# A change to a kernel

A Trainium2 kernel in raw Bass. Each change is traced through the code before it is run; then its result is given, and at the end why.

## The inputs

From the reference program:

~~~python
D_MODEL = 1024
BATCH = 1
SEQ = 256
DEPTH = 2
DEC_BATCH = 1
DEC_SEQ = 1024
PAST_LEN = 256
GRID_W = 64
N_EVEN = (DEPTH + 1) // 2
N_ODD = DEPTH // 2
A_WIDTH = D_MODEL // 2
A_GROUPS = 4
A_GROUP_DIM = A_WIDTH // A_GROUPS
CHUNK = 128
B_HEADS = 4
B_DK = (D_MODEL // 2) // B_HEADS
B_DV = (D_MODEL // 2) // B_HEADS
RET_CHUNK = 128
ROPE_BASE = 10000.0
ROPE_PAIRS_AXIS = B_DK // 4
POOL_WINDOWS = (2, 4, 8, 16)
POOL_GROUPS = len(POOL_WINDOWS)
POOL_DIM = D_MODEL // POOL_GROUPS
D_FF = 4 * D_MODEL
EPS = 1e-6
QK_W = B_HEADS * B_DK
V_W = B_HEADS * B_DV
IN_SPLITS = (A_WIDTH, 2 * A_WIDTH, 2 * A_WIDTH + QK_W, 2 * A_WIDTH + 2 * QK_W,
             2 * A_WIDTH + 2 * QK_W + V_W, 2 * A_WIDTH + 2 * QK_W + 2 * V_W)
IN_WIDTH = 2 * A_WIDTH + 2 * QK_W + 3 * V_W
OUT_WIDTH = A_WIDTH + V_W
kernel_name = "hybrid_gmlp_retention_pool_diffusion_step"
_drawn_inputs = setup_inputs
def setup_inputs(seed: int = 0) -> dict:
    key = jax.random.key(seed)
    ks = jax.random.split(key, 24)
    f32 = jnp.float32
    nrm = lambda k, shape, s: jax.random.normal(k, shape, f32) * s
    gammas = 1.0 - 2.0 ** (-5.0 - jnp.arange(B_HEADS, dtype=f32))
    decay_base = jnp.log(-jnp.log(gammas))
    return {
        "x_prompt": nrm(ks[0], (BATCH, SEQ, D_MODEL), 1.0),
        "x_sample": nrm(ks[1], (DEC_BATCH, DEC_SEQ, D_MODEL), 1.0),
        "state_ret": nrm(ks[2], (DEC_BATCH, N_EVEN, 2, B_HEADS, B_DK, B_DV), 0.5),
        "c": nrm(ks[3], (DEC_BATCH, D_MODEL), 1.0),
        "c_ctx": nrm(ks[4], (D_MODEL,), 1.0),
        "ada_w": nrm(ks[5], (DEPTH, D_MODEL, 6 * D_MODEL), 0.5 * D_MODEL ** -0.5),
        "ada_b": nrm(ks[6], (DEPTH, 6 * D_MODEL), 0.01),
        "norm_mix": 1.0 + nrm(ks[7], (DEPTH, D_MODEL), 0.05),
        "norm_mlp": 1.0 + nrm(ks[8], (DEPTH, D_MODEL), 0.05),
        "mlp_w1": nrm(ks[9], (DEPTH, D_MODEL, D_FF), D_MODEL ** -0.5),
        "mlp_w2": nrm(ks[10], (DEPTH, D_FF, D_MODEL), D_FF ** -0.5),
        "ev_w_in": nrm(ks[11], (N_EVEN, D_MODEL, IN_WIDTH), D_MODEL ** -0.5),
        "ev_w_s": nrm(ks[12], (N_EVEN, A_GROUPS, CHUNK, CHUNK), CHUNK ** -0.5),
        "ev_b_s": 1.0 + nrm(ks[13], (N_EVEN, A_GROUPS, CHUNK), 0.1),
        "ev_vnorm": 1.0 + nrm(ks[14], (N_EVEN, A_GROUPS, A_GROUP_DIM), 0.05),
        "ev_decay": decay_base[None, None, :] + nrm(ks[15], (N_EVEN, 2, B_HEADS), 0.1),
        "ev_w_out": nrm(ks[16], (N_EVEN, OUT_WIDTH, D_MODEL), OUT_WIDTH ** -0.5),
        "od_w_pool": nrm(ks[17], (N_ODD, POOL_GROUPS, POOL_DIM, POOL_DIM), POOL_DIM ** -0.5),
        "od_pool_scale": 1.0 + nrm(ks[18], (N_ODD, D_MODEL), 0.1),
        "final_norm": 1.0 + nrm(ks[19], (D_MODEL,), 0.05),
    }
def setup_inputs(seed=0):
    import zlib
    import numpy as np
    out = dict(_drawn_inputs(seed))
    spreads = {}
    factors = {'ev_b_s': 3.946,
     'ev_vnorm': 7.988,
     'state_ret': 2.749,
     'norm_mlp': 2.959,
     'od_pool_scale': 3.259}
    for name, (base, spread) in spreads.items():
        noise = np.random.default_rng([zlib.crc32(name.encode()), seed]).standard_normal(out[name].shape)
        drawn = base * np.exp(spread * noise) if base else spread * noise
        out[name] = __import__('jax').numpy.asarray(drawn.astype(out[name].dtype))
    for name, factor in factors.items():
        out[name] = (out[name] * factor).astype(out[name].dtype)
    return out
~~~

## The kernel

This version passes the check below. Parts that the changes do not touch are left out, as marked.

~~~python
import numpy as np
import concourse.bass as bass
from concourse import mybir
F32 = mybir.dt.float32
F32R = mybir.dt.float32r
ALU = mybir.AluOpType
ACT = mybir.ActivationFunctionType
P = 128
D = 1024
DT = D // P
SAMPLE, PROMPT = 1024, 256
T = SAMPLE + PROMPT
NT = T // P
NS = SAMPLE // P
HEADS = 4
HW = HEADS * P
F = 4096
UC = 256
# ... lines 19 to 25 left out
TB = [(0, 512, 1), (512, 512, 1), (1024, 256, 0)]
NTB = len(TB)
GRP = NTB * DT
GRID_W = 64
IN_UNITS = ([("v", i, 512 + i * UC, True) for i in range(2)] + [("q", 0, 1024, False)]
            + [("u", i, i * UC, False) for i in range(2)] + [("q", 1, 1024 + UC, False)]
            + [("k", i, 1536 + i * UC, False) for i in range(2)]
            + [("val", i, 2048 + i * UC, True) for i in range(2)] + [("gf", i, 2560 + i * UC, True) for i in range(2)]
            + [("gb", i, 3072 + i * UC, True) for i in range(2)])
# ... lines 35 to 37 left out
U_MLP = [U_OUT + N_OUT, U_OUT + N_OUT + 2 * NCH + 1]
U_POOL = U_MLP[1] - 1
IN_GROUPS = [NT if tok else NTB * HT for _, _, _, tok in IN_UNITS]
IN_CUM = [sum(IN_GROUPS[:i]) for i in range(N_IN + 1)]
ADA_BATCH = NMOD // NCH
# ... lines 43 to 72 left out
def after(eng, sem, n):
    if isinstance(n, int) and n <= 0:
        return
    eng.wait_ge(sem, n)
def build(nc, ctx, x_prompt, x_sample, state_ret, c, c_ctx, ada_w, ada_b, norm_mix, norm_mlp, mlp_w1, mlp_w2,
# ... lines 78 to 84 left out
    hH = at("hH", A_H, [P, DT, T], F32R)
    hL = at("hL", A_L, [P, DT, T], F32R)
    X = at("X", A_X, [P, DT, T])
# ... lines 88 to 99 left out
    xnT = at("xnT", A_H, [P, DT, T])
# ... lines 101 to 115 left out
    gate_st = at("gate_st", A_M, [P, NT, UC])
# ... lines 117 to 151 left out
    A_V = off[0]
    r_b = [at(f"relu{i}", A_V + 2 * i, [P, 512]) for i in range(3)]
    acc2 = [at("acc0", A_E + 15, [P, T]), at("acc1", A_V + 6, [P, T])]
# ... lines 155 to 160 left out
    S = [[at("SF0", A_AD, [P, HEADS, P]), at("SF1", A_AD + 2, [P, HEADS, P])],
         [at("SB0", A_M + 18, [P, HEADS, P]), at("SB1", A_V + 8, [P, HEADS, P])]]
    assert base + (A_V + 13) * KB <= nc.sbuf_usable_end, (base + (A_V + 13) * KB, nc.sbuf_usable_end)
    bank = [nc.alloc_psum_tensor(f"bank{i}", [P, 512], F32) for i in range(8)]
    ADA_BANK, WS_BANK = bank[7], bank[6]
    ADA_COL0 = 4 * DT
    x_dram = nc.dram_tensor("x_spill", [P, DT, T], F32, kind="Internal").ap()
    a_dram = nc.dram_tensor("a_spill", [2, P, HEADS, T], F32, kind="Internal").ap()
    s_dram = nc.dram_tensor("state_spill", [2, NT, P, HEADS * P], F32, kind="Internal").ap()
    g_dram = nc.dram_tensor("gate_spill", [4, P, NT, UC], F32, kind="Internal").ap()
# ... lines 171 to 180 left out
    def sem(name, n=None):
        return nc.alloc_semaphore(name) if n is None else [nc.alloc_semaphore(f"{name}{i}") for i in range(n)]
    const_in, ones_ok, x_loaded, ada0_in = sem("const_in"), sem("ones_ok"), sem("x_loaded", NTB), sem("ada0_in", 8)
    fill_ok, vec_mm, vec_ev, silu_ok = sem("fill_ok"), sem("vec_mm"), sem("vec_ev"), sem("silu_ok")
    dec_exp, dec_neg, dec_tab = sem("dec_exp"), sem("dec_neg"), sem("dec_tab")
    xt_mm, xt_ev, x_spilled, ada0_mm, mod_ok, gain_ok = (sem("xt_mm"), sem("xt_ev"), sem("x_spilled"), sem("ada0_mm"),
                                                         sem("mod_ok"), sem("gain_ok"))
    xn_v, row_ok, row_mm, a_shi, a_slo = sem("xn_v"), sem("row_ok"), sem("row_mm"), sem("a_shi"), sem("a_slo")
    w_raw, w_hi, w_lo, a_raw, a_mm = sem("w_raw"), sem("w_hi"), sem("w_lo"), sem("a_raw"), sem("a_mm")
    sq_mm = sem("sq_mm")
    sq_ok, sum_add, sum_mm, rms_ok, rstd_ok = sem("sq_ok"), sem("sum_add"), sem("sum_mm"), sem("rms_ok"), sem("rstd_ok")
    xn_ok, hs_ok, h_hi, h_lo = sem("xn_ok"), sem("hs_ok"), sem("h_hi"), sem("h_lo")
    in_mm, in_ev, ws_in, ws_mm, ws_ev = sem("in_mm"), sem("in_ev"), sem("ws_in"), sem("ws_mm"), sem("ws_ev")
    v_bn, v_stat, v_sd, v_rstd, v_norm = sem("v_bn"), sem("v_stat"), sem("v_sd"), sem("v_rstd"), sem("v_norm")
    sp_mm, t_ok, a_ok, a_hi, a_lo, a_spilled = (sem("sp_mm"), sem("t_ok"), sem("a_ok"), sem("a_hi"), sem("a_lo"),
                                                sem("a_spilled", 2))
    rope_in, swap_in, rot_s, rot_c, rot_ok, gate_out = (sem("rope_in"), sem("swap_in", 2), sem("rot_s"), sem("rot_c"),
                                                        sem("rot_ok"), sem("gate_out"))
    pos_in, tab_exp, tab_ok, state_in, zero_ok = sem("pos_in"), sem("tab_exp"), sem("tab_ok"), sem("state_in"), sem("zero_ok")
    s_out, s_back, a_pr, a_sum = sem("s_out", 2), sem("s_back", 2), sem("a_pr"), sem("a_sum")
    kt_mm, kx_ok, kv_mm, s_ok, new_out = sem("kt_mm"), sem("kx_ok"), sem("kv_mm"), sem("s_ok"), sem("new_out")
# ... lines 202 to 208 stand in the diff
                                              sem("mid_lo", 2))
    m2_mm, m2_ev = sem("m2_mm", 2), sem("m2_ev", 2)
    yn1_ok, yt_ok, yt_mm, yt_eva, yt_evv, y_done = (sem("yn1_ok"), sem("yt_ok"), sem("yt_mm"), sem("yt_eva"),
                                                    sem("yt_evv"), sem("y_done"))
    def cols(tb):
        t0, w, _ = TB[tb]
        return slice(t0, t0 + w)
    def pair_pass(out, w_hi_ap, w_lo_ap, m_hi_ap, m_lo_ap, first, last, weights_moving=False):
        if weights_moving:
# ... lines 218 to 220 left out
        for n, (a, b) in enumerate(terms):
            mm = nc.tensor.matmul(out, a, b, start=first and n == 0, stop=last and n == 2)
        return mm
    X_READY = [(xt_ev, 0), (out_ev, 0), (m2_ev[0], GRP * (NCH - 1)), (pool_ev, 0), (m2_ev[1], GRP * (NCH - 1))]
    TURN = {0: 0, 1: 1, 3: 2}
    def total_bank(q, tb):
        return (bank[6], bank[5], bank[4])[tb] if q in TURN else (bank[6], bank[0], bank[1])[tb]
# ... lines 228 to 231 left out
    def xn_done(tb, d):
        return ((xn_ok, xn_v)[d % 2], 4 * tb + d // 2 + 1)
    def xn_total(q):
        return 0 if q == 0 else GRP // 2 + GRP * (TURN[q] - 1)
    def slot_free(U):
# ... lines 237 to 240 left out
        if U <= U_MLP[0] + 1:
            return (out_mm, NTB * HT * (U - 2 - U_OUT + 1))
# ... lines 243 to 249 left out
    def _(sp):
# ... lines 251 to 263 left out
        def raw_mlp(l, ch, second):
            U = U_MLP[l] + 2 * ch + second
            if second:
                raw(U, w2_v[l][:, bass.ds(ch * HT, HT), :], HT)
            else:
                raw(U, w1_v[l][:, :, bass.ds(ch * UC, UC)])
        def ada_tile(n, l, col):
            after(sp, a_sum, n)
            sp.dma_start(ada_st[:, :, :], ada_v[l][:, :, bass.ds(col, P)]).then_inc(a_raw, 16)
# ... lines 273 to 278 stand in the diff
        raw_static(1)
        sp.wait_ge(xt_ev, GRP)
        sp.dma_start(x_dram, X[:, :, :]).then_inc(x_spilled, 16)
        def ada_l0(n):
            ada_tile(n, 0, (2 * DT + n) * P)
        for v in range(N_IN):
            is_u = IN_UNITS[v][0] == "u"
            n_ada = ADA_BATCH * ADA_IN_UNITS.get(v, 0)
            if v in ADA_IN_UNITS:
# ... lines 288 to 298 left out
            if is_u:
                for tb in range(NTB):
                    if tb > 0:
                        ada_l0(n_ada + tb)
                    for f in range(HT):
# ... lines 304 to 306 left out
                        sp.dma_start(a_dram[0][:, g, cols(tb)], gaH[i % 2][:, 0:w].bitcast(F32)).then_inc(a_spilled[i % 2], 16)
                        sp.wait_ge(a_lo, i + 1)
                        sp.dma_start(a_dram[1][:, g, cols(tb)], gaL[i % 2][:, 0:w].bitcast(F32)).then_inc(a_spilled[i % 2], 16)
# ... lines 310 to 315 left out
            if v == 10:
                sp.wait_ge(a_sum, ADA_IN)
                for d in range(2):
                    sp.dma_start(S[d][0][:, :, :], state_ret[0, 0, d].rearrange("h d e -> d h e")).then_inc(state_in, 16)
            for st in R_UNITS.get(v, ()):
                for d in range(2):
# ... lines 322 to 326 left out
                    else:
                        sp.wait_ge(s_ok, 2 * advances_before(st - 1) + d + 1)
                    sp.dma_start(s_dram[d][n], S[d][b][:, :, :].rearrange("p h e -> p (h e)")).then_inc(s_out[b], 16)
        sp.wait_ge(in_mm, IN_CUM[N_IN])
        sp.wait_ge(a_spilled[0], 16 * 2 * NTB * HT)
        sp.wait_ge(a_spilled[1], 16 * 2 * NTB * HT)
        sp.wait_ge(s_ok, 2 * len(ADVANCE))
        for d in range(2):
            sp.dma_start(new_state[0, 0, d].rearrange("h d e -> d h e"), S[d][NT % 2][:, :, :]).then_inc(new_out, 16)
# ... lines 336 to 370 stand in the diff
            for n in tiles[:1]:
                ada_l0(n)
            raw_static(U_OUT + 2 + u)
            for n in tiles[1:]:
                ada_l0(n)
        def mlp0_loads(ch, next0, next1):
            n0 = ADA_L0 + ADA_BATCH * ch
            col = ADA_BATCH * P * ch
            ada_tile(n0, 1, col)
            next0()
            ada_tile(n0 + 1, 1, col + P)
            ada_tile(n0 + 2, 1, col + 2 * P)
# ... lines 383 to 397 left out
    def _(act):
# ... lines 399 to 404 left out
        def square(q, i):
# ... lines 406 to 412 left out
            elif add is None:
                dst = acc2[q % 2][:, cols(t)]
# ... lines 415 to 417 left out
            nc.scalar.activation(dst, X[:, d, cols(t)], ACT.Square).then_inc(sq_ok, 1)
        def rms(q, tb):
# ... lines 420 to 423 left out
            nc.scalar.activation(acc2[q % 2][:, cols(tb)], total_bank(q, tb)[:, 0:TB[tb][1]], ACT.Sqrt, bias=eps_t[:, :],
                                 scale=1.0 / D).then_inc(rms_ok, 1)
        def apply_hi(q, tb):
            w, cond = TB[tb][1:]
            act.wait_ge(gain_ok, (1, 2, 0, 5)[q])
            for d in range(DT):
# ... lines 430 to 432 left out
                if q == 0:
                    act.wait_ge(hs_ok, i + 1)
                    nc.scalar.activation(hH[:, d, cols(tb)], hs_b[i % 2][:, 0:w], ACT.Copy).then_inc(h_hi, 1)
                else:
                    act.wait_ge(xn_ok, xn_total(q) + DT * tb + d + 1)
                    nc.scalar.activation(hH[:, d, cols(tb)], xn_b[i % 2][:, 0:w], ACT.Identity,
                                         scale=gain[q][:, d, cond:cond + 1], bias=shift(q, d, cond)).then_inc(h_hi, 1)
        act.dma_start(csm[:, :], small_const).then_inc(const_in, 16)
# ... lines 441 to 444 left out
        for r, v in vecs:
            act.dma_start(rows[r:r + v.shape[0], :], v).then_inc(const_in, 16)
        act.dma_start(ada_rows[0:2 * NMOD, :], ada_b.rearrange("l (k p) -> (l k) p", p=P)).then_inc(const_in, 16)
        act.dma_start(dec[:, :], ev_decay.rearrange("o a h -> o (a h)").to_broadcast([P, 8])).then_inc(const_in, 16)
        act.wait_ge(const_in, 16 * 10)
# ... lines 450 to 470 left out
        def swap_halves(hd):
            after(act, rot_ok, hd - 1)
            act.wait_ge(in_ev, IN_CUM[IN_UNITS.index(("qk"[hd // HEADS], hd % HEADS // HT, 1024 + P * (hd - hd % HT), False))] + HT + hd % HT + 1)
            for a, b in ((0, P // 2), (P // 2, 0)):
                act.dma_start(swap[hd % 2][a:a + P // 2, :], qk[b:b + P // 2, hd, 0:SAMPLE]).then_inc(swap_in[hd % 2], 16)
        G, gates = 0, 0
        for ui, (kind, half, _, tok) in enumerate(IN_UNITS):
            for g in range(IN_GROUPS[ui]):
# ... lines 479 to 487 left out
                act.wait_ge(in_mm, G + 1)
                if tok:
                    src = bank[G if ui == 0 and g < 8 else G % 4][:, 0:UC]
                    lo, hi = half * UC, (half + 1) * UC
                    if kind == "v":
                        ev = nc.scalar.activation(vtok[:, g, lo:hi], src, ACT.Gelu_apprx_tanh)
                    elif kind == "val":
                        if half == 0 and g == 0:
                            for s in a_spilled:
                                act.wait_ge(s, 16 * 2 * NTB * HT)
                        ev = nc.scalar.activation(val[:, g, lo:hi], src, ACT.Copy)
# ... lines 499 to 505 stand in the diff
                    w = TB[tb][1]
                    src = bank[G % 4][:, 0:w]
                    if kind == "u":
                        i = (half * NTB + tb) * HT + f
                        if i == 0:
                            act.wait_ge(ws_ev, 1)
                        after(act, a_ok, i - 1)
                        ev = nc.scalar.activation(ug[i % 2][:, 0:w], src, ACT.Gelu_apprx_tanh)
                    else:
                        if kind == "q" and half == 0 and g == 0:
                            act.wait_ge(x_spilled, 16)
                        hd = (HEADS if kind == "k" else 0) + HT * half + f
                        ev = nc.scalar.activation(qk[:, hd, cols(tb)], src, ACT.Copy,
                                                  scale=float(P) ** -0.5 if kind == "k" else 1.0)
                ev.then_inc(in_ev, 1)
                G += 1
                if kind in "qk" and tb == 1 and hd >= HT:
                    swap_halves(hd)
# ... lines 524 to 529 stand in the diff
                act.wait_ge(sp_mm, 2 * NTB * HT)
# ... lines 531 to 538 stand in the diff
            if 0 <= m < NT:
                act.wait_ge(bt_mm, m + 1)
                nc.scalar.activation(hH[:, HEADS:DT, m * P:(m + 1) * P],
                                     bank[6 + m % 2][:, :].rearrange("p (h i) -> p h i", h=HEADS), ACT.Copy).then_inc(b_hi, 1)
            n = k - 1
            if 0 <= n < NT:
                act.wait_ge(y_stat, n + 1)
                nc.scalar.activation(rmv[n % 2][:, :, 1], rmv[n % 2][:, :, 1], ACT.Sqrt, bias=eps_t[:, :]).then_inc(y_sd, 1)
            if 0 <= n < NT:
                act.wait_ge(y_nmr, n + 1)
# ... lines 549 to 564 left out
        def mlp(l, ch, first=False, last=False):
            q = 2 * l + 1
            U = U_MLP[l] + 2 * ch
            n0 = NTB * HT * ch
            def hidden_hi(g):
                act.wait_ge(sqr_ok[l], n0 + g + 1)
                if g == 0:
                    after(act, m2_mm[l], GRP * ch)
                act_ = nc.scalar.activation(midH[:, g % HT, cols(g // HT)], r_b[g % 3][:, 0:TB[g // HT][1]], ACT.Copy)
# ... lines 574 to 577 left out
            for g in range(NTB * HT):
                if first and g == 2:
                    apply_hi(q, 2)
                act.wait_ge(m1_mm[l], n0 + g + 1)
                after(act, mid_lo[l], n0 + g - 2)
# ... lines 583 to 589 left out
            if not (l == 1 and last):
                split_hi(U + 2, (m1_mm[l], NTB * HT * (ch + 1)), U_MLP[l] % 2)
            if last:
# ... lines 593 to 601 left out
        mlp(0, NCH - 1, last=True)
# ... lines 603 to 611 left out
        def pool_hi(n):
            d = POOL_TILES[n]
            act.wait_ge(pp, n + 1)
            for p0, t0, w, cond in segs:
                e = nc.scalar.activation(hH[:, d, t0:t0 + w], prow[n % 2][pool_dst(d)][:, p0:p0 + w], ACT.Copy)
# ... lines 617 to 633 left out
        mlp(1, NCH - 1, last=True)
# ... lines 635 to 638 left out
    def _(pool):
# ... lines 640 to 644 left out
        def add_square(q, i):
# ... lines 646 to 651 left out
            nc.gpsimd.tensor_tensor(acc2[q % 2][:, cols(t)], acc2[q % 2][:, cols(t)], sq_b[add % 2][:, 0:TB[t][1]], ALU.add).then_inc(sum_add, 1)
        def apply_xn(q, tb):
            pool.wait_ge(rstd_ok, NTB * q + tb + 1)
            for d in range(DT):
                i = GRP * TURN[q] + DT * tb + d
                after(pool, h_lo, i - 1)
                nc.gpsimd.tensor_tensor(xn_b[i % 2][:, 0:TB[tb][1]], X[:, d, cols(tb)], acc2[q % 2][:, cols(tb)],
                                        ALU.mult).then_inc(xn_ok, 1)
        def ada_product(n, pr):
            pool.wait_ge(a_raw, 16 * (n + 1))
            pool.wait_ge(silu_ok, 1)
            c0, c1 = (sc2[:, :, i].unsqueeze(2).to_broadcast([P, DT, P]) for i in range(2))
            nc.gpsimd.tensor_tensor(ada_pr[pr][:, :, :], ada_st[:, :, :], c0, ALU.mult).then_inc(a_pr, 1)
# ... lines 665 to 677 stand in the diff
            pool.wait_ge(swap_in[hd % 2], 32 * (hd // 2 + 1))
            nc.gpsimd.tensor_tensor(qk[:, hd, 0:SAMPLE], qk[:, hd, 0:SAMPLE], rope[:, 0, :], ALU.mult).then_inc(rot_c, 1)
        for ui, (kind, half, _, tok) in enumerate(IN_UNITS):
            split_lo(ui + 1)
            n_ada = ADA_BATCH * ADA_IN_UNITS.get(ui, 0)
            if ui in ADA_IN_UNITS and kind != "u":
                for j in range(ADA_BATCH):
                    ada_product(n_ada + j, 0)
            if kind == "u":
# ... lines 687 to 696 left out
            if kind in "qk" and ui > 2 or kind == "u" and half == 1:
                h0 = 0 if kind == "u" else (HEADS if kind == "k" else 0) + HT * half
# ... lines 699 to 705 left out
            if ui == 13:
                for d in range(2):
                    pool.wait_ge(s_ok, 2 * advances_before(NS - 1))
                    pool.wait_ge(s_out[0], 16 * NS)
                    nc.gpsimd.memset(S[d][NS % 2][:, :, :], 0.0).then_inc(zero_ok, 1)
        pool.wait_ge(tab_ok, 2)
        pool.wait_ge(in_mm, IN_CUM[N_IN])
        for k in range(NT + 2):
            if k < NT:
                after(pool, y_mm, 2 * (k - 1))
                for d in range(2):
                    nc.gpsimd.tensor_tensor(qd[k % 2][:, d, :, :], qk[:, 0:HEADS, k * P:(k + 1) * P], tab[:, 2 + d, :, :],
                                            ALU.mult).then_inc(qd_ok, 1)
            n = k - 2
            if n >= 0:
# ... lines 721 to 723 left out
                nc.gpsimd.tensor_tensor(y1, y1, gt[n % 2][:, 1, :, :].rearrange("p a n -> p (a n)"), ALU.mult).then_inc(gm_b, 1)
# ... lines 725 to 728 left out
        pool.wait_ge(y_mm, 2 * NT)
# ... lines 730 to 737 left out
        def mlp(l, ch, first=False, last=False):
# ... lines 739 to 747 left out
            if not (l == 1 and last):
# ... lines 749 to 751 left out
            if last:
# ... lines 753 to 757 left out
        mlp(0, NCH - 1, last=True)
# ... lines 759 to 764 left out
        pool.wait_ge(rstd_ok, NTB * 3)
        def pool_xn(n):
            d = POOL_TILES[n]
            after(pool, pp, n - 1)
            for p0, t0, w in segs:
                e = nc.gpsimd.tensor_tensor(prow[n % 2][0][:, p0:p0 + w], X[:, d, t0:t0 + w], acc2[0][:, t0:t0 + w], ALU.mult)
            e.then_inc(pxn, 1)
        def pool_lo(n):
            d = POOL_TILES[n]
            pool.wait_ge(p_hi, n + 1)
            for p0, t0, w in segs:
                e = nc.gpsimd.tensor_tensor(hL[:, d, t0:t0 + w], prow[n % 2][pool_dst(d)][:, p0:p0 + w],
                                            hH[:, d, t0:t0 + w].bitcast(F32), ALU.subtract)
# ... lines 778 to 788 left out
        mlp(1, NCH - 1, last=True)
    @block.vector
    def _(dve):
        V = nc.vector
        def rstd(q, tb):
            dve.wait_ge(rms_ok, NTB * q + tb + 1)
            V.reciprocal(acc2[q % 2][:, cols(tb)], acc2[q % 2][:, cols(tb)]).then_inc(rstd_ok, 1)
        def gains(q, dst=None):
            l, m = q // 2, q % 2
            v0 = (32 if m else 16) + DT * l
            V.scalar_tensor_tensor(out=gain[q][:, :, :], in0=mod[:, l, 3 * DT * m + DT:3 * DT * m + 2 * DT, :], scalar=1.0,
                                   in1=vec[:, v0:v0 + DT].unsqueeze(2).to_broadcast([P, DT, 2]),
                                   op0=ALU.add, op1=ALU.mult).then_inc(gain_ok, 1)
# ... lines 802 to 807 left out
        def apply(q, tb):
            w, cond = TB[tb][1:]
            def modulated(d):
                i = GRP * TURN[q] + DT * tb + d
                if q == 0:
                    dve.wait_ge(*xn_done(tb, d))
                    src = xnT[:, d, cols(tb)]
                else:
                    dve.wait_ge(xn_ok, xn_total(q) + DT * tb + d + 1)
                    src = xn_b[i % 2][:, 0:w]
                after(dve, h_lo, i - 1)
                V.tensor_scalar(hs_b[i % 2][:, 0:w], src, gain[q][:, d, cond:cond + 1], shift(q, d, cond),
                                ALU.mult, ALU.add).then_inc(hs_ok, 1)
            def lower(d):
# ... lines 822 to 824 left out
                V.tensor_tensor(hL[:, d, cols(tb)], hs_b[i % 2][:, 0:w], hH[:, d, cols(tb)].bitcast(F32),
                                ALU.subtract).then_inc(h_lo, 1)
            for d in range(DT):
                if q > 0 and tb == 0 and d in (3, 6):
                    rstd(q, d // 3)
# ... lines 830 to 835 left out
        def ada_reduce(n, j, pr, batch):
# ... lines 837 to 840 left out
            for i, src in enumerate((ada_pr[pr], ada_st)):
                dve.wait_ge(a_pr, 2 * n + i + 1)
                e = V.tensor_reduce(ada_sum[pr][:, j, i, :], src[:, :, :].rearrange("p k n -> p n k"), mybir.AxisListType.X,
# ... lines 844 to 852 left out
        def update(mm, n, ev, src, gate_ap, t, d, own):
# ... lines 854 to 856 left out
            V.scalar_tensor_tensor(out=X[:, d, cols(t)], in0=src[:, 0:TB[t][1]], scalar=gate_ap, in1=X[:, d, cols(t)],
                                   op0=ALU.mult, op1=ALU.add).then_inc(ev, 1)
# ... lines 859 to 861 left out
        V.tensor_scalar(ned[:, :], dec[:, :], -1.0, None, ALU.mult).then_inc(dec_neg, 1)
# ... lines 863 to 866 left out
        for i, (t, d) in enumerate(BY_BLOCK):
            dve.wait_ge(xt_mm, i + 1)
            V.tensor_copy(X[:, d, cols(t)], bank[i % 4][:, 0:TB[t][1]]).then_inc(xt_ev, 1)
        for tb in range(NTB):
            rstd(0, tb)
            dve.wait_ge(rstd_ok, tb + 1)
            for d in range(1, DT, 2):
                V.tensor_tensor(xnT[:, d, cols(tb)], X[:, d, cols(tb)], acc2[0][:, cols(tb)], ALU.mult).then_inc(xn_v, 1)
# ... lines 875 to 879 left out
        for tb in range(NTB):
# ... lines 881 to 886 left out
        for n in range(NT):
            dve.wait_ge(in_ev, IN_CUM[1] + n + 1)
# ... lines 889 to 898 left out
        for n in range(NT):
            for g in range(4):
                a, j = vtok[:, n, g * P:(g + 1) * P], 4 * n + g
                e = V.tensor_scalar(a, a, vmv[:, j, 0:1], vmv[:, j, 1:2], ALU.subtract, ALU.mult)
# ... lines 903 to 906 left out
        for half in range(HT):
            ui = 3 + half
            b = ADA_IN_UNITS[ui]
            for g6 in range(NTB * HT):
# ... lines 911 to 915 left out
                V.scalar_tensor_tensor(out=ga[i % 2][:, 0:w].rearrange("p (c i) -> p c i", **chunks),
# ... lines 917 to 919 left out
                                       op0=ALU.mult, op1=ALU.add).then_inc(t_ok, 1)
                dve.wait_ge(t_ok, i + 1)
                dve.wait_ge(in_ev, IN_CUM[ui] + g6 + 1)
                V.tensor_tensor(ga[i % 2][:, 0:w], ga[i % 2][:, 0:w], ug[i % 2][:, 0:w], ALU.mult).then_inc(a_ok, 1)
# ... lines 924 to 927 left out
        for hd in range(2 * HEADS):
            dve.wait_ge(swap_in[hd % 2], 32 * (hd // 2 + 1))
            V.tensor_tensor(swap[hd % 2][:, :], swap[hd % 2][:, :], rope[:, 1, :], ALU.mult).then_inc(rot_s, 1)
# ... lines 931 to 941 left out
        for j, st in enumerate(ADVANCE):
            for d in range(2):
                dve.wait_ge(kt_mm, 2 * j + d + 1)
                after(dve, kv_mm, 2 * (j - 2) + d + 1)
                V.tensor_tensor(kx[j % 2][:, d, :, :], bank[4 + d][:, :].rearrange("p (h e) -> p h e", h=HEADS),
                                kd[:, 4 * d:4 * d + 4].unsqueeze(2).to_broadcast([P, HEADS, P]), ALU.mult).then_inc(kx_ok, 1)
            for d in range(2):
                src, dst = S[d][st % 2], S[d][(st + 1) % 2]
                dve.wait_ge(kv_mm, 2 * j + d + 1)
                after(dve, s_ok, 2 * (j - 1) + d + 1)
                if st == NS:
                    dve.wait_ge(zero_ok, 2)
                after(dve, s_out[(st + 1) % 2], 16 * 2 * ((st + 1) // 2))
                for h in range(HEADS):
                    e = V.scalar_tensor_tensor(out=dst[:, h, :], in0=src[:, h, :], scalar=cd[:, 4 * d + h:4 * d + h + 1],
# ... lines 957 to 963 stand in the diff
                after(dve, y_mm, 2 * (k - 1))
                for d in range(2):
                    V.tensor_tensor(pt[k % 2][:, d, :, :], bank[k % 2][:, :].rearrange("p (h i) -> p h i", h=HEADS),
                                    tab[:, d, :, :], ALU.mult).then_inc(pt_ok, 1)
            m = k - 3
            if 0 <= m < NT:
                dve.wait_ge(b_hi, m + 1)
                V.tensor_tensor(hL[:, HEADS:DT, m * P:(m + 1) * P], bank[6 + m % 2][:, :].rearrange("p (h i) -> p h i", h=HEADS),
                                hH[:, HEADS:DT, m * P:(m + 1) * P].bitcast(F32), ALU.subtract).then_inc(b_lo, 1)
            m = k - 2
            if 0 <= m < NT:
# ... lines 975 to 977 left out
                V.tensor_tensor(y0, y0, gt[m % 2][:, 0, :, :].rearrange("p a n -> p (a n)"), ALU.mult).then_inc(gm_f, 1)
            n = k - 1
            if 0 <= n < NT:
                for d in range(2):
                    dve.wait_ge(y_mm, 2 * n + d + 1)
                    for h in range(HEADS):
                        e = V.bn_stats(rst[n % 2][:, HEADS * d + h, :], bank[2 + 2 * (n % 2) + d][:, h * P:(h + 1) * P])
                e.then_inc(y_bn, 1)
                dve.wait_ge(y_bn, n + 1)
                after(dve, yn_ok, 2 * (n - 1))
                for j in range(2 * HEADS):
                    e = V.bn_aggr(rmv[n % 2][:, j, :], rst[n % 2][:, j, :])
                e.then_inc(y_stat, 1)
                dve.wait_ge(y_sd, n + 1)
                V.reciprocal(rmv[n % 2][:, :, 1], rmv[n % 2][:, :, 1]).then_inc(y_rstd, 1)
# ... lines 993 to 1001 stand in the diff
            u, j = i // (NTB * HT), i % (NTB * HT) // 2
            if i % 2 == 1 and u < len(ADA_OUT_TILES) and j < len(ADA_OUT_TILES[u]):
                ada_reduce(ADA_OUT_TILES[u][j], j, 1, BATCHES_IN + u)
                if j == len(ADA_OUT_TILES[u]) - 1:
                    ada_halves(ADA_OUT_TILES[u][j], 1, BATCHES_IN + u, j + 1)
        dve.wait_ge(a_mm, BATCHES_L0)
        mods(0, 5 * DT, NMOD, ADA_COL0 + 4 * 3 * DT, 3)
        def mlp(l, ch, first=False, last=False):
            n0 = NTB * HT * ch
            n_ada = ADA_L0 + ADA_BATCH * ch
            def hidden_lo(g):
                dve.wait_ge(mid_hi[l], n0 + g + 1)
                w = TB[g // HT][1]
                V.tensor_tensor(midL[:, g % HT, cols(g // HT)], r_b[g % 3][:, 0:w],
                                midH[:, g % HT, cols(g // HT)].bitcast(F32), ALU.subtract).then_inc(mid_lo[l], 1)
# ... lines 1017 to 1020 left out
            for g in range(NTB * HT):
                if first and g == 2:
                    apply(2 * l + 1, 2)
                dve.wait_ge(relu_ok[l], n0 + g + 1)
                r = r_b[g % 3][:, 0:TB[g // HT][1]]
                V.tensor_tensor(r, r, r, ALU.mult).then_inc(sqr_ok[l], 1)
                if g > 0:
                    hidden_lo(g - 1)
                if l == 0 and g == (3 if first else 1):
                    ada_reduce(n_ada, 0, 1, BATCHES_L0 + ch)
            hidden_lo(NTB * HT - 1)
            for i, (t, d) in enumerate(BY_BLOCK):
                if l == 0 and i in (1, DT + 1):
                    j = 1 + i // DT
                    ada_reduce(n_ada + j, j, 1, BATCHES_L0 + ch)
                if l == 0 and i == DT + 4:
                    ada_halves(n_ada + ADA_BATCH - 1, 1, BATCHES_L0 + ch)
# ... lines 1038 to 1044 stand in the diff
        mlp(0, 0, first=True)
        with dve.Fori(1, NCH - 1) as ch:
            mlp(0, ch)
        mlp(0, NCH - 1, last=True)
        dve.wait_ge(a_mm, BATCHES_L0 + NCH)
        mods(1, 0, NMOD, 0, 4)
        gains(2)
        V.tensor_tensor(gpool[:, :, :], mod[:, 1, 2 * DT:3 * DT, :], vec[:, 56:56 + DT].unsqueeze(2).to_broadcast([P, DT, 2]),
                        ALU.mult).then_inc(gain_ok, 1)
        gains(3)
        dve.wait_ge(gain_ok, 5)
        def pooled(n):
            d = POOL_TILES[n]
# ... lines 1058 to 1068 left out
            for p0, w in ((PADW, SAMPLE), (SAMPLE + 3 * PADW, PROMPT)):
                for side, a in ((0, p0), (1, p0 + w - PADW)):
                    e = V.tensor_tensor(res[:, a:a + PADW], res[:, a:a + PADW], edges[:, g, side, :], ALU.mult)
            e.then_inc(pe_ok, 1)
            dve.wait_ge(pe_ok, n + 1)
            V.scalar_tensor_tensor(out=res[:, PADW:PW - PADW], in0=res[:, PADW:PW - PADW], scalar=1.0 / WINDOWS[g],
                                   in1=row[0][:, PADW:PW - PADW], op0=ALU.mult, op1=ALU.subtract).then_inc(pp, 1)
        def pool_updates(n):
            for i in range(PAIRS * n, PAIRS * (n + 1)):
                if i == GRP - NTB + 1:
                    rstd(3, 0)
                t, d = BY_POOL[i]
                update(pool_mm, i + 1, pool_ev, bank[i % 4], gpool[:, d, TB[t][2]:TB[t][2] + 1], t, d, None)
        pw_n = [0]
        dve.wait_ge(pz_ok, 1)
        for n in range(DT):
            pooled(n)
            if n >= 3 and n % 2 == 1:
                pool_updates(n // 2 - 1)
        pool_updates(DT // 2 - 1)
        mlp(1, 0, first=True)
# ... lines 1090 to 1097 stand in the diff
            dve.wait_ge(yt_mm, 2 * n + 2)
            V.tensor_copy(ytok[:, n, 512:1024], bank[(2 * n + 1) % 4][:, :]).then_inc(yt_evv, 1)
    @block.tensor
    def _(pe):
        def ada_total(batch, tiles, pr, col):
            pe.wait_ge(a_slo, batch + 1)
            for j in range(tiles):
                for i in range(2):
                    out = ADA_BANK[:, col(4 * j + 2 * i)]
                    nc.tensor.matmul(out, ada_sH[pr][:, j, i, :], ones_r[:, 0:2], start=True, stop=False)
                    mm = nc.tensor.matmul(out, ada_sL[pr][:, j, i, :], ones_r[:, 0:2], start=False, stop=True)
            mm.then_inc(a_mm, 1)
        def total(q, tb):
            need = 1 + max(a for (t, d), a in ADDS[q].items() if t == tb and a is not None)
            pe.wait_ge(sum_add, ADD_BASE[q] + need)
            nc.tensor.matmul(total_bank(q, tb)[:, 0:TB[tb][1]], ones[:, :], acc2[q % 2][:, cols(tb)], start=True, stop=True).then_inc(sum_mm, 1)
        pe.wait_ge(const_in, 16 * 10)
# ... lines 1115 to 1117 left out
        for tb in range(NTB):
            pe.wait_ge(x_loaded[tb], 16)
            n0 = TB[tb][0] // P
            for d in range(DT):
                i = DT * tb + d
                after(pe, xt_ev, i - 3)
                for n in range(TB[tb][1] // P):
                    mm = nc.tensor.transpose(bank[i % 4][:, n * P:(n + 1) * P], xtok[:, n0 + n, d * P:(d + 1) * P], ident)
# ... lines 1126 to 1162 left out
        G = 0
        pe.wait_ge(mod_ok, 1)
        for ui, (kind, half, _, tok) in enumerate(IN_UNITS):
            pe.wait_ge(w_lo, ui + 1)
            wH, wL = (r[ui % 2][:, :].rearrange("p (k n) -> p k n", k=DT) for r in (ringH, ringL))
            if ui == 0:
                for tb in range(NTB):
                    for k in range(DT):
                        pe.wait_ge(h_lo, DT * tb + k + 1)
                        for g in range(TB[tb][0] // P, (TB[tb][0] + TB[tb][1]) // P):
                            if k == 0:
                                after(pe, in_ev, g - 7)
                            ts = slice(g * P, (g + 1) * P)
                            mm = pair_pass(bank[g % 8][:, 0:UC], wH[:, k, :], wL[:, k, :], hH[:, k, ts], hL[:, k, ts],
# ... lines 1177 to 1179 left out
                G = IN_GROUPS[0]
            for g in range(0 if ui > 0 else G, IN_GROUPS[ui]):
                tb = (0 if g < 4 else 1 if g < 8 else 2) if tok else g // HT
                after(pe, in_ev, G - 3)
                for k in range(DT):
                    if tok:
                        ts = slice(g * P, (g + 1) * P)
                        mm = pair_pass(bank[G % 4][:, 0:UC], wH[:, k, :], wL[:, k, :], hH[:, k, ts], hL[:, k, ts],
                                       k == 0, k == DT - 1, weights_moving=True)
                    else:
                        fs = slice((g % HT) * P, (g % HT + 1) * P)
                        mm = pair_pass(bank[G % 4][:, 0:TB[tb][1]], wH[:, k, fs], wL[:, k, fs], hH[:, k, cols(tb)],
                                       hL[:, k, cols(tb)], k == 0, k == DT - 1)
                mm.then_inc(in_mm, 1)
                G += 1
                if kind == "u":
# ... lines 1196 to 1210 left out
            if ui - 1 in ADA_IN_UNITS:
                b = ADA_IN_UNITS[ui - 1]
                c0 = ADA_COL0 + 4 * ADA_BATCH * b
                ada_total(b, ADA_BATCH, 0, lambda i: slice(c0 + i, c0 + i + 2))
# ... lines 1215 to 1219 left out
        pe.wait_ge(in_ev, G)
        pe.wait_ge(s_ok, 2 * len(ADVANCE))
        for k in range(NT + 3):
            if k < NT:
# ... lines 1224 to 1227 left out
                mm.then_inc(sc_mm, 1)
# ... lines 1229 to 1236 left out
            if 0 <= n < NT:
                pe.wait_ge(s_back[n % 2], 32 * (n // 2 + 1))
                for d in range(2):
                    pe.wait_ge(pt_ok, 2 * n + d + 1)
                    pe.wait_ge(qd_ok, 2 * n + d + 1)
                    after(pe, yn_ok, 2 * (n - 2) + d + 1)
                    for h in range(HEADS):
                        out = bank[2 + 2 * (n % 2) + d][:, h * P:(h + 1) * P]
                        nc.tensor.matmul(out, pt[n % 2][:, d, h, :], val[:, n, h * P:(h + 1) * P], start=True, stop=False)
                        mm = nc.tensor.matmul(out, qd[n % 2][:, d, h, :], S[d][n % 2][:, h, :], start=False, stop=True)
                    mm.then_inc(y_mm, 1)
        pe.wait_ge(b_lo, NT)
        G = 0
        for u in range(N_OUT):
            U = U_OUT + u
            pe.wait_ge(w_lo, U + 1)
            wH, wL = (r[U % 2][:, :].rearrange("p (k n) -> p k n", k=DT) for r in (ringH, ringL))
            for g in range(NTB * HT):
                tb, fs = g // HT, slice((g % HT) * P, (g % HT + 1) * P)
                after(pe, out_ev, G - 3)
# ... lines 1257 to 1263 stand in the diff
                G += 1
                if u == N_OUT - 1 and g == 2 * HT - 1:
                    total(1, 0)
            if 0 < u <= len(ADA_OUT_TILES):
                c1 = ADA_COL0 + 4 * ADA_OUT_TILES[u - 1][0]
                ada_total(BATCHES_IN + u - 1, len(ADA_OUT_TILES[u - 1]), 1, lambda i: slice(c1 + i, c1 + i + 2))
        def ada_of_chunk(ch):
            c2 = 4 * ADA_BATCH * ch
            ada_total(BATCHES_L0 + ch, ADA_BATCH, 1,
                      lambda i: slice(c2 + i, c2 + i + 2) if isinstance(ch, int) else bass.ds(c2 + i, 2))
        def mlp(l, ch, first=False, last=False):
            UA, n0 = U_MLP[l] + 2 * ch, NTB * HT * ch
# ... lines 1276 to 1279 left out
            if first:
                for k in range(DT):
# ... lines 1282 to 1284 left out
                    for f in range(HT):
                        mm = pair_pass(bank[f][:, 0:TB[0][1]], aH[:, k, f * P:(f + 1) * P], aL[:, k, f * P:(f + 1) * P],
                                       hH[:, k, cols(0)], hL[:, k, cols(0)], k == 0, k == DT - 1)
                        if k == DT - 1:
                            mm.then_inc(m1_mm[l], 1)
            for tb in range(1 if first else 0, NTB):
                if first:
                    pe.wait_ge(h_lo, GRP * (l + 1) + DT * (tb + 1))
                for f in range(HT):
                    g = HT * tb + f
                    after(pe, relu_ok[l], n0 + g - 1)
                    for k in range(DT):
                        mm = pair_pass(bank[g % 2][:, 0:TB[tb][1]], aH[:, k, f * P:(f + 1) * P], aL[:, k, f * P:(f + 1) * P],
                                       hH[:, k, cols(tb)], hL[:, k, cols(tb)], k == 0, k == DT - 1)
# ... lines 1299 to 1302 left out
            for tb in range(NTB):
                pe.wait_ge(mid_lo[l], n0 + HT * (tb + 1))
                for d in range(DT):
                    i = DT * tb + d
                    after(pe, m2_ev[l], GRP * ch + i - 3)
                    for k in range(HT):
                        mm = pair_pass(bank[2 + i % 4][:, 0:TB[tb][1]], bH[:, k, d * P:(d + 1) * P], bL[:, k, d * P:(d + 1) * P],
                                       midH[:, k, cols(tb)], midL[:, k, cols(tb)], k == 0, k == HT - 1)
                    mm.then_inc(m2_mm[l], 1)
                if last and tb > 0:
                    total(2 * l + 2, tb - 1)
            if last:
# ... lines 1315 to 1318 left out
        mlp(0, NCH - 1, last=True)
# ... lines 1320 to 1327 left out
        for i, (tb, d) in enumerate(BY_POOL):
# ... lines 1329 to 1333 left out
            after(pe, pool_ev, i - 3)
            fs = slice((d % 2) * P, (d % 2 + 1) * P)
            for k in (2 * g, 2 * g + 1):
                mm = pair_pass(bank[i % 4][:, 0:TB[tb][1]], wH[:, k, fs], wL[:, k, fs], hH[:, k, cols(tb)], hL[:, k, cols(tb)],
                               k == 2 * g, k == 2 * g + 1)
            mm.then_inc(pool_mm, 1)
        for j in range(GRP - PAIRS, GRP):
            add_square(j)
        mlp(1, 0, first=True)
        with pe.Fori(1, NCH - 1) as ch:
            mlp(1, ch)
        mlp(1, NCH - 1, last=True)
        for n in range(NT):
            tb = 0 if n < 4 else 1 if n < 8 else 2
            pe.wait_ge(yt_ok, DT * (tb + 1))
            for half, ev in ((0, yt_eva), (1, yt_evv)):
                after(pe, ev, n - 1)
                for j in range(4):
                    mm = nc.tensor.transpose(bank[(2 * n + half) % 4][:, j * P:(j + 1) * P], yT[:, 4 * half + j, n * P:(n + 1) * P],
                                             ident)
                mm.then_inc(yt_mm, 1)
_INS = ["x_prompt", "x_sample", "state_ret", "c", "c_ctx", "ada_w", "ada_b", "norm_mix", "norm_mlp", "mlp_w1", "mlp_w2",
        "ev_w_in", "ev_w_s", "ev_b_s", "ev_vnorm", "ev_decay", "ev_w_out", "od_w_pool", "od_pool_scale", "final_norm"]
_OUTS = [((1, PROMPT, D), "float32"), ((1, SAMPLE, D), "float32"), ((1, 1, 2, HEADS, P, P), "float32")]
# ... lines 1358 to 1378 left out
def kernel(**inputs):
# ... lines 1380 to 1384 left out
    for name, a in [(n, inputs[n]) for n in _INS] + list(constants().items()):
        a = np.ascontiguousarray(a)
        arrays[f"in_{name}_dram"] = a
        args.append(nc.dram_tensor(f"in_{name}_dram", a.shape, mybir.dt.from_np(a.dtype), kind="ExternalInput").ap())
    for i, (shape, dtype) in enumerate(_OUTS):
        args.append(nc.dram_tensor(f"out_{i}_dram", shape, mybir.dt.from_np(np.dtype(dtype)), kind="ExternalOutput").ap())
# ... lines 1391 to 1394 left out
~~~

## The check

Each version is built for the chip and then run in the instruction-level simulator with its race detector on. The run must end, and the outputs must be finite and agree with the reference within bounds. A version can fail by a data race, a semaphore race, a deadlock, NaN or inf, wrong values, a read of memory that it has not written, or a refusal by the build. The simulator fills memory that was never written with NaN and refuses most reads of bytes that still belong to an earlier tile.

## Change 1, to the kernel above

~~~diff
--- before.py
+++ after.py
@@ -202,7 +202,7 @@
     sc_mm, pt_ok, qd_ok, y_mm, y_bn, y_stat = sem("sc_mm"), sem("pt_ok"), sem("qd_ok"), sem("y_mm"), sem("y_bn"), sem("y_stat")
     y_sd, y_rstd, y_nmr, yn_ok, gate_in = sem("y_sd"), sem("y_rstd"), sem("y_nmr"), sem("yn_ok"), sem("gate_in", 2)
     gm_f, gm_b, b_ok, bt_mm, b_hi, b_lo = sem("gm_f"), sem("gm_b"), sem("b_ok"), sem("bt_mm"), sem("b_hi"), sem("b_lo")
-    x_back, a_back, out_mm, out_ev = sem("x_back"), sem("a_back"), sem("out_mm"), sem("out_ev")
+    x_back, a_back, out_mm, out_ev = sem("x_back", NTB), sem("a_back"), sem("out_mm"), sem("out_ev")
     pz_ok, pxn, ph, pw, pe_ok, pp = sem("pz_ok"), sem("pxn"), sem("ph"), sem("pw"), sem("pe_ok"), sem("pp")
     p_hi, p_lo, pool_mm, pool_ev = sem("p_hi"), sem("p_lo"), sem("pool_mm"), sem("pool_ev")
     m1_mm, relu_ok, sqr_ok, mid_hi, mid_lo = (sem("m1_mm", 2), sem("relu_ok", 2), sem("sqr_ok", 2), sem("mid_hi", 2),
@@ -273,6 +273,8 @@
         for tb in range(NTB):
             n0, n1 = TB[tb][0] // P, (TB[tb][0] + TB[tb][1]) // P
             sp.dma_start(xtok[:, n0:n1, :], x_in[tb]).then_inc(x_loaded[tb], 16)
+            if tb == 0:
+                sp.wait_ge(const_in, 16 * 10)
         for i in range(8):
             sp.dma_start(ada0[i][:, :, :], ada_v[0][:, :, i * UC:(i + 1) * UC]).then_inc(ada0_in[i], 16)
         raw_static(0)
@@ -336,35 +338,37 @@
         sp.wait_ge(s_out[0], 16 * NT)
         sp.wait_ge(s_out[1], 16 * NT)
         sp.wait_ge(new_out, 32)
-        sp.wait_ge(gate_out, 16 * 4)
-        def chunk_loads(k):
+        def state_loads(k):
+            after(sp, y_mm, 2 * (k - 1))
+            for d in range(2):
+                sp.dma_start(S[d][k % 2][:, :, :].rearrange("p h e -> p (h e)"), s_dram[d][k]).then_inc(s_back[k % 2], 16)
+        def gate_loads(k):
             after(sp, gm_f, k - 1)
             after(sp, gm_b, k - 1)
             for d in range(2):
                 sp.dma_start(gt[k % 2][:, d, :, :],
                              g_dram[2 * d:2 * d + 2, :, k, :].rearrange("h p n -> p h n")).then_inc(gate_in[k % 2], 16)
-            after(sp, y_mm, 2 * (k - 1))
-            for d in range(2):
-                sp.dma_start(S[d][k % 2][:, :, :].rearrange("p h e -> p (h e)"), s_dram[d][k]).then_inc(s_back[k % 2], 16)
-        chunk_loads(0)
-        chunk_loads(1)
-        sp.dma_start(hH[:, 0:HEADS, :].bitcast(F32), a_dram[0]).then_inc(a_back, 16)
-        sp.dma_start(hL[:, 0:HEADS, :].bitcast(F32), a_dram[1]).then_inc(a_back, 16)
+        state_loads(0)
+        state_loads(1)
+        sp.wait_ge(gate_out, 32 * 4)
+        gate_loads(0)
+        gate_loads(1)
         raw_static(U_OUT + 1)
         sp.wait_ge(x_spilled, 16)
         for k in range(2, NT):
-            chunk_loads(k)
-            for tb in range(2):
-                if k == 4 * (tb + 1) + 2:
-                    sp.wait_ge(sc_mm, 4 * (tb + 1))
-                    sp.wait_ge(qd_ok, 8 * (tb + 1))
-                    sp.dma_start(X[:, :, cols(tb)], x_dram[:, :, cols(tb)]).then_inc(x_back, 16)
-        if 4 * 2 + 2 >= NT:
-            sp.wait_ge(qd_ok, 16)
-            sp.dma_start(X[:, :, cols(1)], x_dram[:, :, cols(1)]).then_inc(x_back, 16)
-        sp.wait_ge(sc_mm, NT)
-        sp.wait_ge(qd_ok, 2 * NT)
-        sp.dma_start(X[:, :, cols(2)], x_dram[:, :, cols(2)]).then_inc(x_back, 16)
+            state_loads(k)
+            gate_loads(k)
+            part, g = (hH, hL)[k % 2], (k - 2) // 2
+            sp.dma_start(part[:, g, :].bitcast(F32), a_dram[k % 2][:, g, :]).then_inc(a_back, 16)
+            if k in (6, 7):
+                sp.wait_ge(sc_mm, 4)
+                sp.wait_ge(qd_ok, 8)
+                ds = slice(4 * (k - 6), 4 * (k - 5))
+                sp.dma_start(X[:, ds, cols(0)], x_dram[:, ds, cols(0)]).then_inc(x_back[0], 16)
+        for tb in (1, 2):
+            sp.wait_ge(sc_mm, min(4 * (tb + 1), NT))
+            sp.wait_ge(qd_ok, 2 * min(4 * (tb + 1), NT))
+            sp.dma_start(X[:, :, cols(tb)], x_dram[:, :, cols(tb)]).then_inc(x_back[tb], 16)
         sp.wait_ge(y_mm, 2 * NT)
         for u in range(N_OUT):
             tiles = ADA_OUT_TILES[u] if u < len(ADA_OUT_TILES) else []
@@ -499,7 +503,7 @@
                     else:
                         if g == 0:
                             act.wait_ge(rot_ok, 2 * HEADS)
-                            after(act, gate_out, 16 * gates)
+                            after(act, gate_out, 32 * gates)
                         ev = nc.scalar.activation(gate_st[:, g, :], src, ACT.Silu)
                 else:
                     tb, f = g // HT, g % HT
@@ -524,6 +528,10 @@
                 if ui == 2 and g == 3:
                     act.wait_ge(v_stat, NT)
                     nc.scalar.activation(vmv[:, :, 1], vmv[:, :, 1], ACT.Sqrt, bias=eps_t[:, :]).then_inc(v_sd, 1)
+                if kind in ("gf", "gb") and g % (NT // 2) == NT // 2 - 1:
+                    act.wait_ge(in_ev, G)
+                    n0 = g + 1 - NT // 2
+                    act.dma_start(g_dram[gates][:, n0:g + 1, :], gate_st[:, n0:g + 1, :]).then_inc(gate_out, 16)
                 if g == 0:
                     split_static(ui + 1)
             if kind == "u" and half == 1:
@@ -531,8 +539,6 @@
                 swap_halves(0)
                 swap_halves(1)
             if kind in ("gf", "gb"):
-                act.wait_ge(in_ev, G)
-                act.dma_start(g_dram[gates], gate_st[:, :, :]).then_inc(gate_out, 16)
                 gates += 1
         for k in range(NT + 3):
             m = k - 3
@@ -665,13 +671,15 @@
             nc.gpsimd.tensor_tensor(ada_st[:, :, :], ada_st[:, :, :], c1, ALU.mult).then_inc(a_pr, 1)
         nc.gpsimd.memset(ones[:, :], 1.0).then_inc(fill_ok, 1)
         nc.gpsimd.memset(eps_t[:, :], EPS).then_inc(fill_ok, 1)
+        def start_xn(tb):
+            pool.wait_ge(rstd_ok, tb + 1)
+            for d in range(0, DT, 2):
+                nc.gpsimd.tensor_tensor(xnT[:, d, cols(tb)], X[:, d, cols(tb)], acc2[0][:, cols(tb)], ALU.mult).then_inc(xn_ok, 1)
         for i in range(GRP):
             add_square(0, i)
         pool.wait_ge(xt_mm, GRP)
         for tb in range(NTB):
-            pool.wait_ge(rstd_ok, tb + 1)
-            for d in range(0, DT, 2):
-                nc.gpsimd.tensor_tensor(xnT[:, d, cols(tb)], X[:, d, cols(tb)], acc2[0][:, cols(tb)], ALU.mult).then_inc(xn_ok, 1)
+            start_xn(tb)
         split_lo(0)
         def rotate_cos(hd):
             pool.wait_ge(rope_in, 16)
@@ -957,7 +965,7 @@
                                                in1=bank[6 + d][:, h * P:(h + 1) * P], op0=ALU.mult, op1=ALU.add)
                 e.then_inc(s_ok, 1)
         dve.wait_ge(tab_ok, 2)
-        dve.wait_ge(gate_out, 16 * 4)
+        dve.wait_ge(gate_out, 32 * 4)
         for k in range(NT + 3):
             if k < NT:
                 dve.wait_ge(sc_mm, k + 1)
@@ -993,9 +1001,10 @@
                 dve.wait_ge(y_rstd, n + 1)
                 V.scalar_tensor_tensor(out=rnm[n % 2][:, :], in0=rmv[n % 2][:, :, 0], scalar=-1.0, in1=rmv[n % 2][:, :, 1],
                                        op0=ALU.mult, op1=ALU.mult).then_inc(y_nmr, 1)
-        dve.wait_ge(x_back, 16 * NTB)
         dve.wait_ge(mod_ok, 2)
         for i, (t, d) in enumerate(BY_PAIR):
+            if d == 0:
+                dve.wait_ge(x_back[t], 32 if t == 0 else 16)
             update(out_mm, i + 1, out_ev, bank[i % 4], mod[:, 0, 2 * DT + d, TB[t][2]:TB[t][2] + 1], t, d, None)
             if i == GRP - NTB:
                 rstd(1, 0)
@@ -1038,7 +1047,7 @@
                 n = GRP * ch + i
                 update(m2_mm[l], n + 1, m2_ev[l], bank[2 + i % 4], mod[:, l, 5 * DT + d, TB[t][2]:TB[t][2] + 1], t, d,
                        (m2_ev[l], n + 1 - GRP))
-            if last:
+            if last and l == 0:
                 rstd(2 * l + 2, 0)
                 rstd(2 * l + 2, 1)
                 rstd(2 * l + 2, 2)
@@ -1090,8 +1099,10 @@
         with dve.Fori(1, NCH - 1) as ch:
             mlp(1, ch)
         mlp(1, NCH - 1, last=True)
-        dve.wait_ge(rstd_ok, NTB * 5)
         for t, d in BY_BLOCK:
+            if d == 0:
+                rstd(4, t)
+                dve.wait_ge(rstd_ok, NTB * 4 + t + 1)
             V.scalar_tensor_tensor(out=yT[:, d, cols(t)], in0=X[:, d, cols(t)], scalar=vec[:, 48 + d:49 + d],
                                    in1=acc2[0][:, cols(t)], op0=ALU.mult, op1=ALU.mult).then_inc(yt_ok, 1)
         for n in range(NT):
@@ -1257,7 +1268,7 @@
                 order = [4, 5, 6, 7, 0, 1, 2, 3]
                 for k in order:
                     if G == 0 and k == 0:
-                        pe.wait_ge(a_back, 32)
+                        pe.wait_ge(a_back, 16 * 2 * HEADS)
                     mm = pair_pass(bank[G % 4][:, 0:TB[tb][1]], wH[:, k, fs], wL[:, k, fs], hH[:, k, cols(tb)],
                                    hL[:, k, cols(tb)], k == order[0], k == order[-1])
                 mm.then_inc(out_mm, 1)
~~~

### Trace

1. Hunks in order.
 - `x_back` becomes a list of NTB=3.
 - SP waits `const_in` 160 after the first x load.
 - SP chunk phase: `chunk_loads` splits into state and gate loads, `gate_out` wait moves after two state loads and becomes 128, the `a_dram` reload becomes eight DMAs on `a_back`, and X reload becomes four DMAs on `x_back[t]`.
 - ACT: gate spill in two halves, `gate_out` 32 per unit.
 - Pool: `start_xn` helper.
 - DVE: `gate_out` 128; `x_back[t]` per block; `rstd(4, ·)` moves from the end of `mlp(1, last)` into the `yT` loop.
 - PE: `a_back` wait 128.

2. `const_in`. ACT issues its const DMAs with no printed wait before them and itself waits 160. SP stalls the later x and ada0 loads and everything behind them. No printed const DMA follows on SP, so no cycle appears.

3. Gate spill. NT=10, so the test fires at g=4 (rows 0..4) and g=9 (rows 5..9). `act.wait_ge(in_ev, G)` runs after `G += 1`, so the last evacuation is complete. `gates` still rises after the unit. Can g=0 of the next unit overwrite rows being read? It waits `32 * gates`, and exactly two DMAs per finished unit have been issued, so that count is full. Writes of rows 5..9 during the first DMA touch other bytes. Four units give 128, matching the SP and DVE waits.

4. State loads before the gate wait. They write S[d][0] and S[d][1]. SP has already waited `s_ok` 2*len(ADVANCE), both `s_out` at 160 and `new_out` 32, so updates, spills and the output read are finished. `gate_st` is 10*256*4 = 10 KiB from A_M, ending at A_M+10, below SB0 at A_M+18. The still-running gate spill is untouched. Gate loads come after `gate_out` 128. Closed.

5. Reordered loads in the loop. k=2 waits `y_mm` 2, then `gm_f` 1 and `gm_b` 1; k=9 waits 16, then 8 and 8. These concern chunk k-2, whose loads were issued earlier. No cycle.

6. `a_dram` reload. k=2: hH, g=0, a_dram[0]; k=3: hL, g=0, a_dram[1]; k=9: hL, g=3. Eight DMAs make 128, which PE awaits before its first k=0 operand. The earlier `in_mm` and `a_spilled` waits free hH/hL rows 0..3 and make the DRAM data valid; ACT and DVE write only rows HEADS:DT in this phase. Closed.

7. X reload. The wait `x_spilled` before the first q evacuation indicates that qk occupies X's bytes. At k=6 and k=7 SP waits `sc_mm` 4 and `qd_ok` 8, chunks 0..3 being tokens 0..511, and loads d 0:4 then 4:8. Block 1 waits 8 and 16, block 2 waits 10 and 20. Each matches its tokens. `x_back[0]` reaches 32, the others 16.

8. DVE and `x_back`. The definition of `BY_PAIR` is left out, but PE's loops visit blocks 0,1,2 within each pair of d, f rising, so d=0 is the first visit to each block under matching order. Waits are 32, 16, 16. ACT squares follow `out_ev`, hence the load. Closed. Pool's helper is called in the same order with the same waits.

9. Final norm on DVE. Previously `rstd(4,0..2)` ran and `rstd_ok` 15 was awaited before any yT. Now t=0: `rstd(4,0)` waits `rms_ok` 13, `rstd_ok` reaches 13 and is awaited, and eight yT products raise `yt_ok` to 8. Only then comes `rstd(4,1)` with `rms_ok` 14, then 15 for t=2. Values are right: acc2[0] columns of block t are reciprocated before use.

10. What else did the old order guard? `total_bank(4, tb)`: 4 is not in TURN, so blocks use bank[6], bank[0], bank[1]. ACT's `rms(4, tb)` reads that bank and raises `rms_ok`. PE's transposes write `bank[(2 * n + half) % 4]`: n=0 writes bank 0 then bank 1, n=1 writes 2 and 3, n=2 returns to 0 and 1.

11. Is PE's n=0, half=1 transpose into bank[1] ordered after ACT's read of bank[1] in `rms(4,2)`? PE first waits `yt_ok` DT*1 = 8. `after(pe, ev, n - 1)` has count -1 for n=0 and returns. Before the diff, `yt_ok` 1 already implied `rms_ok` 15. Now `yt_ok` 8 implies only `rms_ok` 13, from block 0. PE's own issue of total(4,2) precedes the transpose, but its result is exactly what ACT must still read; `sum_mm` runs from PE to ACT, nothing returns.

12. Could hidden lines close it? The PE lines between `mlp(1, NCH - 1, last=True)` and the transposes are all printed and hold no `rms_ok` wait. The lines hidden after `if last:` may issue the last total, but ACT's read must follow that total. A return wait there is not shown. ACT's interleaving for bank 0 is left out: rms(4,1) might precede the last squares and so be ordered through `sum_add`. Bank 1 gets no such help, since rms(4,2) follows the last sum. ACT's own order protects its `ytok` evacuation, not PE's write.

13. The Trainium skill's PSUM page makes a TensorE write and a ScalarE read of one bank and quadrant at once a collision, and asks for a semaphore guard by bank. On usual timing, eight 512-wide DVE products may delay PE past the short Sqrt, yet that delay is no ordering.

14. Forecast: spills, reloads and counts balance. The fault met is the unordered pair on bank[1], ACT's `rms(4,2)` read against PE's first transposes, with bank[0] possibly likewise. The values might survive by timing, but a race detector should report it.

Verdict before the run: it fails with a data race (chance of passing: 12 in 100).

### Result

The version failed with a data race.

~~~text
PsumBankConflict: PSUM bank conflict (core 0): PE WRITE(bank0) and the earlier Activation READ(bank0) both use PSUM bank 0, partitions 0-31, and nothing orders them: the earlier instruction is Activation instruction #981 and engine PE is only synchronized with Activation instructions through #980.
Prior Instruction I-2011 : ACT Activation wait:S[sum_mm]>=11 out=[dt.float32@acc0_140_set+512:[[1280, 128], [1, 512]]] in=[dt.float32@bank0_set:[[512, 128], [1, 512]], dt.float32@eps_t_122_set:[[1, 128], [1, 1]], 0.0009765625, 0] func=ActivationFunctionType.Sqrt  update:S[rms_ok]++1
Current Instruction I-12430 :  PE Matmult wait:S[yt_ok]>=8 out=[dt.float32@bank0_set:[[512, 128], [1, 128]]] in=[dt.float32@csm_112_set:[[194, 128], [1, 128]], dt.float32@yT_110_set:[[10240, 128], [1, 128]]] start_tensor_calc=True stop_tensor_calc=True is_transpose=True tile_size=(128, 128) tile_position=(0, 0) 
~~~

## Trying a fix

Steps 11 and 12 found this: Activation #981 is `rms(4, 1)` reading bank 0, while PE's first transpose waits only `yt_ok` 8, implying `rms_ok` 13. Bank 1 and `rms(4, 2)` share the gap. One PE wait for `rms_ok` 15 covers both and keeps DVE's per-block start.

~~~diff
--- before.py
+++ after.py
@@ -1355,4 +1355,5 @@
             mlp(1, ch)
         mlp(1, NCH - 1, last=True)
+        pe.wait_ge(rms_ok, NTB * 5)
         for n in range(NT):
             tb = 0 if n < 4 else 1 if n < 8 else 2
~~~

Five norms with three blocks each bring `rms_ok` to 15, the count `rstd(4, 2)` already awaits, so PE writes banks 0 and 1 only after ACT's last reads. The last total likely stands in the left-out lines of `mlp` before the wait, so no cycle arises. A further conflict over `yT` or `ytok` storage, whose placement is left out, could still show, but the first `yT` writes passed unreported. Chance of passing: 90 in 100.

The patched version passed the check.

The run confirms that the wait for 15 closes the reported pair and that nothing further shows in the simulator; the patched version was not run on a chip. It cures the fault and keeps the whole change. It gives up PE's bank 0 transpose starting ahead of `rms(4, 2)`, since that bank needs only 14. A wait per half would serve too. The bank 1 pair was never reported. Steps 11 and 12 had not found the bank 0 pair itself: step 11 argues for bank 1, and step 12 leaves bank 0 open.

## Why change 1 failed

Two engines' accesses to one PSUM bank and quadrant must be ordered; the rule comes from the message and the Trainium skill's page on PSUM. Before the change, DVE's wait for `NTB * 5` ahead of any product protected these lines.

That page says overlap raises an error and gives a colliding reader mostly wrong data. Whether the two would overlap on a chip was not run. The eight DVE products before the transpose are ordered after `rms(4, 0)` but not after `rms(4, 1)`, so they may delay PE past the read without ordering it, and harm there is unclear.

The trace in hindsight. Steps 9 to 11 decided it and hold.

Step 14 is off in one point: "The fault met is the unordered pair on bank[1]". The pair reported is on bank[0], with the transpose of n=0, half=0.

Step 12 left bank[0] open because ACT's interleaving is left out; the result settles that it was not ordered. The bank[1] pair is likely unordered too, but no message shows it; in the patched version the wait for 15 covers it.

To carry over. When one wait for a whole batch is split into waits per block, list what else the old total ordered, above all another engine that reuses the PSUM banks which the later blocks' reads still need.
